# A change to a kernel

A Trainium2 kernel in raw Bass. Each change is traced through the code before it is run; then its result is given, and at the end why.

## The inputs

From the reference program:

~~~python
D_MODEL = 1024
BATCH = 1
SEQ = 256
DEPTH = 2
CONV_CH = D_MODEL // 4
CONV_WIDTH = 31
MOBA_HEADS = 4
MOBA_HEAD_DIM = D_MODEL // 16
MOBA_WIDTH = MOBA_HEADS * MOBA_HEAD_DIM
MOBA_BLOCK = 256
MOBA_TOPK = 3
MOBA_Q_CHUNK = 64
GLA_HEADS = 4
GLA_WIDTH = D_MODEL // 2
GLA_DV = GLA_WIDTH // GLA_HEADS
GLA_DK = GLA_DV // 2
GLA_GATE_RANK = 16
GLA_TAU = 16.0
GLA_CHUNK = 32
MIX_WIDTH = CONV_CH + MOBA_WIDTH + GLA_WIDTH
D_FF = 2816
FFN_CONV_WIDTH = 3
NORM_EPS = 1e-6
NEG_INF = -1e30
COL_A = 2 * CONV_CH
COL_B = 3 * MOBA_WIDTH
COL_C_Q = GLA_HEADS * GLA_DK
COL_C_K = GLA_HEADS * GLA_DK
COL_C_V = GLA_WIDTH
COL_C_G = GLA_GATE_RANK
COL_C_R = GLA_WIDTH
COL_C = COL_C_Q + COL_C_K + COL_C_V + COL_C_G + COL_C_R
IN_COLS = COL_A + COL_B + COL_C
CTX_LEN = 256
GRID_W = 64
HEAD_DIM = 64
N_HEADS = D_MODEL // HEAD_DIM
NA_HEADS = N_HEADS // 2
WA_HEADS = N_HEADS - NA_HEADS
WA_KV_HEADS = max(1, WA_HEADS // 4)
NA_KH = 8
NA_KW = 16
WA_WINDOW = 128
WA_BLOCK = 128
N_MOD = 9
def setup_inputs(seed=0):
    out = dict(first_inputs(seed))
    for name, value in second_inputs(seed + 1).items():
        if name != "x":
            out[name + "_2"] = value
    return out
def setup_inputs(seed=0):
    import zlib
    import numpy as np
    out = dict(_drawn_inputs(seed))
    spreads = {}
    factors = {'conv_b': 2.856,
     'conv_ln_b': 5.712,
     'ffn_conv_b': 2.914,
     'b_ada_2': 2.778,
     'norm_g_2': 8.0,
     'qk_norm_g_2': 8.0,
     'na_rpb_2': 8.0,
     'wa_sink_2': 8.0}
    for name, (base, spread) in spreads.items():
        noise = np.random.default_rng([zlib.crc32(name.encode()), seed]).standard_normal(out[name].shape)
        drawn = base * np.exp(spread * noise) if base else spread * noise
        out[name] = __import__('jax').numpy.asarray(drawn.astype(out[name].dtype))
    for name, factor in factors.items():
        out[name] = (out[name] * factor).astype(out[name].dtype)
    return out
~~~

## The kernel

This version passes the check below. Parts that the changes do not touch are left out, as marked.

~~~python
from contextlib import ExitStack
import numpy as np
import concourse.bass as bass
from concourse import mybir
F32 = mybir.dt.float32
F32R = mybir.dt.float32r
BF16 = mybir.dt.bfloat16
I32 = mybir.dt.int32
ALU = mybir.AluOpType
ACT = mybir.ActivationFunctionType
AX = mybir.AxisListType
P = 128
D = 1024
KT = D // P
SEQ = 256
# ... lines 16 to 18 left out
FT = FF // P
PAIRS = FT // 2
# ... lines 21 to 30 left out
GROUPS = ((0, 6), (6, 11))
# ... lines 32 to 74 left out
        self.l, self.blk, self.m0, self.pairs, self.ffn = l, blk, m0, pairs, ffn
def make_plan():
    blocks = []
    total = dict(u=0)
    def add(kind, units, **kw):
        blocks.append(Block(kind, units, total["u"], **kw))
        total["u"] += units
    def ffn(l, blk, groups, which=0):
# ... lines 83 to 97 left out
def first_unit(kind, l, blk=0):
# ... lines 99 to 108 left out
    def __init__(self, s, kind, steps, count, solo, ring, fresh, l=0, blk=0, which=0, ffn=0, old=None, kv_only=False,
                 late=False, proj=None, side=0, mate=None):
        self.s, self.kind, self.steps = s, kind, steps
        self.solo, self.ring, self.fresh = solo, ring, fresh
        self.l, self.blk, self.which, self.ffn, self.old, self.kv_only = l, blk, which, ffn, old, kv_only
        self.late, self.proj, self.side, self.mate = late, proj, side, mate
# ... lines 115 to 120 left out
        self.tok = count["tok"]
# ... lines 122 to 126 left out
        self.hr = count["hr"]
        self.pair = count["pair"]
# ... lines 129 to 131 left out
class Old:
    def __init__(self, s, ring, tok, gate, side=0, place=None, both=None):
        self.s, self.ring, self.tok, self.gate, self.side, self.place, self.both = s, ring, tok, gate, side, place, both
G = None
# ... lines 136 to 146 left out
def make_streams():
    count = {s: dict(tok=0, v=0, upd=0, sq=0, rs=0, sc=0, hr=0, pair=0, grp=0, qk=0, nm=0) for s in "AB"}
    stages = dict(A=[], B=[])
    mode = dict(A=None, B=None)
    side = dict(A=0, B=1)
    both = {}
    def add(s, kind, steps, solo, more, **kw):
        c = count[s]
        mixing = kind == "mix1" or (kind == "norm" and kw["blk"] == 1 and kw["which"] == 0)
        ring = 4 if solo and not mixing else 2
        st = Stage(s, kind, steps, c, solo, ring, mode[s] is not None and mode[s] != ring,
                   side=side[s], **kw)
        mode[s] = ring
        stages[s].append(st)
        c["v"] += sum(u is not None for u in steps)
        for name, n in more.items():
            c[name] += n
        return st
    def norm(s, solo, blk, which, l, old):
        add(s, "norm", [G, G, G, G], solo, dict(tok=1, upd=1 if old else 0, sq=3, rs=1, sc=8, hr=8, nm=1), l=l,
            blk=blk, which=which, old=old)
    def ffn(s, solo, l, blk, which):
        steps = []
        for a, b in GROUPS:
            steps += [up_unit(l, blk, which, m, q) for m in range(a, b)
                      for q in ((0, 2, 1, 3) if blk == 1 and m == 0 else range(4))]
            steps += [down_unit(l, blk, which, half, j) for half in range(2) for j in range(a, b)]
        tok = count[s]["tok"] + PAIRS + 2 * len(GROUPS) - 1
        if blk == 2 and not solo:
            stages[s][-1].place = 1 if s == "A" else None
            if s == "A":
                st = add(s, "ffnj", steps, solo, dict(tok=PAIRS + 2 * len(GROUPS), pair=PAIRS), l=l, blk=blk, ffn=which)
                both[l, which] = st
                old = Old(s, 2, tok, (l, 2 * which), st.side, 0, tok)
            else:
                mate = both[l, which]
                st = add(s, "ffnb", steps[:LEAD] + steps[-TAIL:], solo, dict(tok=1), l=l, blk=blk, ffn=which, mate=mate)
                mate.mate = st
                old = Old(s, 2, st.tok, (l, 2 * which), mate.side, 1, mate.tok + PAIRS + 2 * len(GROUPS) - 1)
# ... lines 186 to 191 stand in the diff
        u0 = first_unit("in1", l)
        o0 = first_unit("out", l, 1)
        steps = [G if u is G else u0 + u for u in MIX1_UNITS]
        steps += [G] * 6
        steps += [G if u is G else o0 + u for u in MIX1_OUT]
        tok = count["A"]["tok"] + 8
        add("A", "mix1", steps, True, dict(tok=9, sq=3, rs=3, hr=4, grp=4), l=l)
        return Old("A", 2, tok, None)
    def in2(s, l, solo, kv_only, late=False):
# ... lines 201 to 203 left out
        if kv_only:
            steps = ka + [va[0], G, va[1], G, va[2], va[3]] + [kv[0], kv[1], G, G]
        else:
            steps = qa + [ka[0], G, ka[1], G, ka[2], ka[3]] + [va[0], G, va[1], G, va[2], va[3]] + kv
# ... lines 208 to 211 left out
    def att2(s, l, solo, proj):
        add(s, "att2", [G] * (19 if solo else 3 * 18), solo, dict(tok=16 + proj.late, grp=16), l=l, proj=proj)
    def out2(s, l, solo):
# ... lines 215 to 247 left out
        self.g, self.final, self.ada = None, False, 0
# ... lines 249 to 259 left out
def make_order():
    todo = {s: weave([Visit(s, st, i, u) for st in STAGES[s] for i, u in enumerate(st.steps)]) for s in "AB"}
    joint = next(i for i, v in enumerate(todo["A"]) if not v.stage.solo)
    shared = {v.unit for v in todo["B"] if v.unit is not None}
# ... lines 264 to 306 left out
    at = {}
# ... lines 308 to 314 left out
        v.final = v.s == "B" or v.unit not in shared
# ... lines 316 to 327 left out
        st = v.stage
# ... lines 329 to 352 left out
    def __init__(self, i, tok, q, keys, v, scale=1.0, causal=None, bias=None, window=None, sink=None, si=0, yi=0,
                 out=None, dst=None):
        self.i, self.tok, self.q, self.keys, self.v, self.scale = i, tok, q, keys, v, scale
# ... lines 356 to 360 left out
        self.steps = 0
        self.mm = None
# ... lines 363 to 368 left out
class Semaphores:
    def __init__(self, new):
# ... lines 371 to 411 left out
        self.r_act = new("r_act")
        self.r_gain = new("r_gain")
        self.mu = new("mu")
        self.centered = new("centered")
        self.ln_out = new("ln_out")
        self.ln_act = new("ln_act")
# ... lines 418 to 423 stand in the diff
        self.evac = new("evac" + s)
        self.upd = new("upd" + s)
        self.fin = new("fin" + s)
        self.squared = new("squared" + s)
        self.summed = new("summed" + s)
        self.stats = new("stats" + s)
# ... lines 430 to 435 left out
        self.h_ready = new("h_ready" + s)
# ... lines 437 to 439 left out
        self.silued = new("silued" + s)
        self.hid_f32 = new("hid_f32" + s)
        self.hid_hi = new("hid_hi" + s)
        self.hid_ready = new("hid_ready" + s)
# ... lines 444 to 458 left out
        self.name, self.half = name, half
# ... lines 460 to 462 left out
def build_kernel(nc, xT, ctxT, wstream, adastream, par, const, imask, cond, outT):
    with ExitStack() as ctx:
        K = 1024
# ... lines 466 to 469 left out
        def at(name, off, shape, dt=F32, limit=SPACE):
            size = int(np.prod(shape[1:])) * (2 if dt == BF16 else 4)
            assert off + size <= limit - (base - whole), (name, off, size)
            return nc.alloc_sbuf_tensor_at(name, shape, dt, offset=base + off)
# ... lines 474 to 492 left out
        S = Semaphores(lambda name: ctx.enter_context(nc.semaphore(name)))
        A, B = Stream("A", 0), Stream("B", 1)
        streams = dict(A=A, B=B)
        AA, AB = 72 * K + 192, 124 * K + 192
        HJ = at("HJ", 40 * K + 192, [P, 2, 2, KT, SEQ], F32R)
# ... lines 498 to 517 left out
            s.SM = sb("SM" + n, [P, 2, 2])
            s.RI = sb("RI" + n, [P, 2, 2])
            s.ES = sb("ES" + n, [P, 2, 2])
        A.SQ = [at("SQA0", AA + 30 * K, [P, 4, SEQ]), at("SQA1", AA + 34 * K, [P, 4, SEQ])]
        B.SQ = [at("SQB0", AB + 20 * K, [P, 4, SEQ]), at("SQB1", AB, [P, 4, SEQ])]
        A.SG = at("SGA", AA + 28 * K, [P, 2 * SEQ])
# ... lines 524 to 529 stand in the diff
        A.PTS = at("PTSA", AA + 26 * K, [P, 2, 2, 512])
        B.PR = at("PRB", AB + 18 * K, [P, 2, 2, SEQ])
        B.PTS = at("PTSB", AB + 22 * K, [P, 2, 2, SEQ])
        ROT = at("ROT", AA + 34 * K, [P, 4, SEQ])
        ROTK = at("ROTK", AA + 38 * K, [P, SEQ])
        BT = at("BT", AA + 40 * K, [P, 64, 48])
        QK1 = at("QK1", AA, [P, 4, SEQ])
        V1 = at("V1", AA + 4 * K, [P, 2, SEQ])
        SGM = at("SGM", AA + 6 * K, [P, 2, SEQ])
        OM = at("OM", AA + 6 * K, [P, 2, SEQ])
        PR1 = at("PR1", AA + 8 * K, [P, 2, 2, SEQ])
        PTS1 = at("PTS1", AA + 12 * K, [P, 2, 2, SEQ])
        QKG = at("QKG", AA + 16 * K, [P, 4, SEQ])
        KD = at("KD", AA + 20 * K, [P, 2, SEQ])
# ... lines 544 to 567 left out
        def shared(st, n):
            h = 4 * ((st.side + n) % 2)
            return banks[:, h:h + 4, :]
# ... lines 571 to 573 left out
            return glue(g.tok) if st.kind == "mix1" else ps(st, g.tok)
        def group_evac(s, st):
            return S.glue if st.kind == "mix1" else s.sem.evac
# ... lines 577 to 593 left out
        def wait(eng, sem, value):
            if isinstance(value, int) and value <= 0:
                return
            eng.wait_ge(sem, value)
        def up_token(st, i, m):
            first = st.tok + (i and GROUPS[0][1] - GROUPS[0][0] + 2)
# ... lines 600 to 642 left out
        def _(sp):
            half = KT // 2
# ... lines 645 to 681 left out
            sp.dma_start(outT[:, 0:half, :], A.X[:, 0:half, :]).then_inc(S.stored, 16)
            sp.wait_ge(A.sem.upd, st.upd + 1)
            sp.dma_start(outT[:, half:half + 2, :], A.X[:, half:half + 2, :]).then_inc(S.stored, 16)
            sp.wait_ge(A.sem.evac, st.old.tok + 1)
            sp.dma_start(outT[:, half + 2:KT, :], A.X[:, half + 2:KT, :]).then_inc(S.stored, 16)
            sp.wait_ge(S.stored, 48)
        @block.gpsimd
        def _(pool):
# ... lines 690 to 703 left out
            def norm(s, st):
# ... lines 705 to 709 left out
            def final(s, st):
# ... lines 711 to 714 left out
            def mix1(s, st):
# ... lines 716 to 726 left out
            def ffn(s, st):
                for i in range(len(st.steps)):
                    if i == LATE_BIAS and st.blk == 1 and st.l == DEPTH - 1:
                        pool.wait_ge(s.sem.done, st.v)
                        bias_table(0)
                    yield
            def ffnj(s, st):
                for i in range(len(st.steps)):
                    if i == LATE_BIAS and st.l == 0 and st.ffn == 1:
                        pool.wait_ge(s.sem.done, st.v)
                        bias_table(1)
                    yield
            def in2(s, st):
                parts = qk_parts(s, st)
                n = 0
                for u in st.steps:
# ... lines 743 to 747 left out
            def att2(s, st):
                for k in range(len(st.steps)):
                    if st.proj.late and k == 1:
                        root(s, st.proj.rs + 3, 16)
                    yield
# ... lines 753 to 760 stand in the diff
            at_step = {}
            for v in ORDER:
                if v.i == 0:
                    at_step[v.stage] = table[v.stage.kind](streams[v.s], v.stage)
                next(at_step[v.stage])
        @block.tensor
        def _(pe):
            now = Counter()
            def open_token(s, st, tok):
                n = st.ring
                need = tok - n + 1
                if st.fresh and tok < st.tok + n:
                    need = max(need, st.tok)
                    if s is A and st.solo and st.blk == 2:
# ... lines 775 to 777 left out
                wait(pe, s.sem.evac, need)
            def open_glue(n):
                wait(pe, S.glue, n - 1)
            def weights():
                g = now.visit.g
                pe.wait_ge(S.w_lo, g + 1)
                return W_lo[:, g % RAW, :], W_hi[:, g % HIGH, :]
# ... lines 785 to 788 left out
            def plain(s, st, b, q, hw):
                wl, wh = weights()
                for t in range(2):
                    for k in range(4):
                        kt = 4 * (q % 2) + k
                        if t == 0 and q < 2:
                            pe.wait_ge(s.sem.h_ready, hw(kt))
# ... lines 796 to 798 left out
                mm.then_inc(s.sem.done, 1)
            def early(s, st, b, q):
                wl, wh = weights()
# ... lines 802 to 809 left out
                mm.then_inc(s.sem.done, 1)
            def feat(s, st, tok, q, h_need=None, lead=0):
                wl, wh = weights()
                b = blocks(st, tok)
                for t in range(2):
                    for k in range(4):
                        kt = 4 * (q % 2) + k
                        if h_need is not None and t == 0:
                            pe.wait_ge(s.sem.h_ready, h_need(kt))
# ... lines 819 to 821 left out
                mm.then_inc(s.sem.done, 1)
            def token(s, st, tok, q):
                wl, wh = weights()
                o = 256 * (q // 2)
                for tt in range(2):
                    out = ps(st, tok)[:, tt, o:o + 256]
                    tk = slice(P * tt, P * tt + P)
                    for k in range(4):
                        kt = 4 * (q % 2) + k
                        c = slice(256 * k, 256 * k + 256)
                        pe.matmul(out, s.H_lo[:, kt, tk], wh[:, c], start=q == 0 and k == 0, stop=False,
                                  skip_group_check=True)
                        pe.matmul(out, s.H_hi[:, kt, tk], wl[:, c], start=False, stop=False, skip_group_check=True)
                        mm = pe.matmul(out, s.H_hi[:, kt, tk], wh[:, c], start=False, stop=kt == KT - 1,
                                       skip_group_check=True)
                mm.then_inc(s.sem.done, 1)
# ... lines 838 to 852 left out
            def norm_sums(s, st):
                if st.old is not None and st.old.both is not None:
                    pe.wait_ge(A.sem.evac, st.old.both + (s is B))
# ... lines 856 to 868 left out
            def norm(s, st):
# ... lines 870 to 878 left out
            def final(s, st):
# ... lines 880 to 884 left out
            def ffn(s, st):
                tok, pair = st.tok, st.pair
                first = True
                for a, b in GROUPS:
                    for m in range(a, b):
# ... lines 890 to 901 left out
                        first = False
                        tok += 1
                    for half in range(2):
                        open_token(s, st, tok)
                        out = blocks(st, tok)
                        for j in range(a, b):
                            wl, wh = weights()
                            pe.wait_ge(s.sem.hid_ready, pair + j + 1)
# ... lines 910 to 916 left out
                            mm.then_inc(s.sem.done, 1)
# ... lines 918 to 924 left out
            def up_part(s, st, q, first):
                wl, wh = weights()
                p = shared(st, 0)
                hw = s.sem.h_ready
# ... lines 929 to 937 left out
                mm.then_inc(s.sem.done, 1)
            def up_both(st, n, q):
                wl, wh = weights()
# ... lines 941 to 947 left out
                mm.then_inc(A.sem.done, 1)
# ... lines 949 to 951 left out
            def down_both(st, n, j, first, last):
                wl, wh = weights()
                p = shared(st, n)
                for k in range(2):
                    for t in range(4):
                        c = slice(512 * k + P * t, 512 * k + P * t + P)
                        mm = joined(p[:, t, :], wl[:, c], wh[:, c], hidden(j, 1, k), hidden(j, 0, k),
                                    first and k == 0, last and k == 1)
                mm.then_inc(A.sem.done, 1)
            def down_part(s, st, old, j, first, last):
                wl, wh = weights()
                out = blocks(old, old.tok)
                for k in range(2):
                    for t in range(4):
                        c = slice(512 * k + P * t, 512 * k + P * t + P)
                        x = slice(SEQ * k, SEQ * k + SEQ)
# ... lines 968 to 973 stand in the diff
                        pe.wait_ge(A.sem.evac, st.tok)
                    up_part(A, st, q, q == 0)
                    yield
                n, i = 0, LEAD
                for a, b in GROUPS:
# ... lines 979 to 988 left out
                    for half in range(2):
                        pe.wait_ge(A.sem.evac, st.tok + n - 1)
                        for j in range(a, b):
                            pe.wait_ge(A.sem.hid_ready, st.pair + j + 1)
# ... lines 993 to 999 left out
            def ffnb(s, st):
# ... lines 1001 to 1013 left out
            def scores(s, st, g):
# ... lines 1015 to 1019 left out
                for n, k in enumerate(g.keys):
                    for h in range(2):
                        b = slice(64 * h, 64 * h + 64)
                        mm = pe.matmul(p[:, h, SEQ * n:SEQ * n + SEQ], g.q[b], k[b], start=True, stop=True,
                                       skip_group_check=True)
# ... lines 1025 to 1041 left out
            def mix1(s, st):
# ... lines 1043 to 1055 left out
                wl, wh = weights()
                for kt in range(KT):
                    pe.wait_ge(s.sem.h_ready, hw(kt))
# ... lines 1059 to 1061 left out
                mm.then_inc(s.sem.done, 1)
# ... lines 1063 to 1117 left out
                for q in range(2):
                    token(s, st, tok + 5, q)
                    yield
                    if q == 0:
# ... lines 1122 to 1125 left out
                        for tt, pair in ((x, y) for x in range(2) for y in range(2)):
                            o = pair * SEQ + tt * P
                            for h in range(2):
                                pe.matmul(out[:, h, o:o + P], VG[:, tt, 256 * pair + P * h:256 * pair + P * h + P],
                                          AT[:, 4 * h + 2 * tt + pair, :], start=True, stop=False,
                                          skip_group_check=True)
# ... lines 1132 to 1190 left out
                for t in range(2):
                    mm = pe.matmul(ln[:, 1, 0:SEQ], con("mean256", 128), AC[:, t, :], start=t == 0, stop=t == 1,
                                   skip_group_check=True)
# ... lines 1194 to 1294 left out
            def att2(s, st):
# ... lines 1296 to 1300 left out
                def at(k, what):
                    if 0 <= k < n:
                        if s is A and what is scores and k == 8:
                            pe.wait_ge(s.sem.roped, st.l + 1)
                            pe.wait_ge(B.sem.evac, KV_READY[st.l])
                        what(s, st, gs[k])
# ... lines 1307 to 1328 left out
                        at(k - 1, probs_t)
                    yield
                    yield
            def out2(s, st):
                pe.wait_ge(s.sem.evac, st.tok)
# ... lines 1334 to 1340 stand in the diff
            at_step = {}
            for n, v in enumerate(ORDER):
                now.visit = v
                if n == FIRST_STEPS:
                    pe.wait_ge(S.con_in, 16)
                    pe.wait_ge(S.par_in, 16)
                if v.i == 0:
                    at_step[v.stage] = table[v.stage.kind](streams[v.s], v.stage)
                next(at_step[v.stage])
        @block.scalar
        def _(act):
            def split(g):
# ... lines 1353 to 1355 left out
                if g >= HIGH:
                    s, n = FREED[g - HIGH]
                    act.wait_ge(streams[s].sem.done, n)
                act.activation(W_hi[:, g % HIGH, :], W_raw[:, g % RAW, :], ACT.Copy).then_inc(S.w_hi, 1)
            def evacuated(s, tok):
                wait(act, s.sem.evac, tok)
            def squares(s, st):
# ... lines 1363 to 1376 left out
                elif st.old.both is not None:
                    act.wait_ge(A.sem.evac, st.old.both)
# ... lines 1379 to 1401 left out
            def norm(s, st):
# ... lines 1403 to 1408 left out
                if st.early is not None:
                    act.wait_ge(s.sem.spread, st.rs + 1)
                    act.activation(ROOT[:, :], ps(st, norm_token(st))[:, 1, 0:SEQ], ACT.Copy).then_inc(S.root_out, 1)
                for part in range(2):
                    for kt in range(4 * part, 4 * part + 4):
                        act.wait_ge(s.sem.scaled, st.sc + kt + 1)
                        if st.blk == 1:
                            act.activation(s.H_hi[:, kt, :], s.TMP[:, kt, :], ACT.Copy).then_inc(s.sem.h_hi, 1)
# ... lines 1417 to 1420 left out
            def final(s, st):
# ... lines 1422 to 1425 left out
            def ffn(s, st):
                for i, (a, b) in enumerate(GROUPS):
                    v = st.v + (i and 6 * (GROUPS[0][1] - GROUPS[0][0]))
                    for n in range(6 * (b - a)):
                        m, j = n // 4 - 1, n % 4
                        if 0 <= m < b - a:
                            p = blocks(st, up_token(st, i, m))
                            pair = st.pair + a + m
                            if j == 0:
                                if st.early is not None and a + m == 0:
                                    act.wait_ge(S.rooted, st.early + 1)
                                else:
                                    act.wait_ge(s.sem.done, v + 4 * m + 4)
                                if st.blk == 1:
                                    o = _par[f"ffn_conv{st.l}"] + 16 * (a + m)
                                    wait(act, s.sem.hid_f32, pair)
# ... lines 1442 to 1447 left out
                                else:
                                    wait(act, s.sem.hid_f32, pair)
                                    act.activation(s.SG[:, :].rearrange("p (a b) -> p a b", a=2), p[:, 0:2, :],
                                                   ACT.Silu).then_inc(s.sem.silued, 1)
                            if j == 1 and st.blk == 1:
                                act.wait_ge(s.sem.conv2, 2 * pair + 1)
                                act.activation(s.SG[:, :], flat(U[:, 0:2, :]), ACT.Silu).then_inc(s.sem.silued, 1)
                            if j == 2:
# ... lines 1456 to 1461 stand in the diff
                n = 0
                for i, (a, b) in enumerate(GROUPS):
                    v = st.v + (i and 6 * (GROUPS[0][1] - GROUPS[0][0]))
                    for k in range(0 if i else LEAD + 1, 6 * (b - a)):
                        m, j = k // 4 - 1, k % 4
                        if 0 <= m < b - a:
                            pair = st.pair + a + m
                            if j == 0:
                                act.wait_ge(s.sem.done, v + 4 * m + 4)
                                wait(act, s.sem.hid_f32, pair)
                                act.activation(SGJ[:, :, :], shared(st, a + m + 2 * i)[:, 0:2, :], ACT.Silu)\
                                   .then_inc(s.sem.silued, 1)
                            if j == 2:
                                act.wait_ge(s.sem.hid_f32, pair + 1)
                                o = 4 * SEQ * m
                                act.activation(HIDJ[:, :, o:o + 2 * SEQ], HFJ[:, :, o + 2 * SEQ:o + 4 * SEQ], ACT.Copy)\
                                   .then_inc(s.sem.hid_hi, 1)
# ... lines 1479 to 1500 left out
            def y_part(s, st, g):
                act.wait_ge(s.sem.pv, g.i + 1)
                act.activation(s.H_hi[g.out], ps(st, g.tok)[:, 0, 0:P], ACT.Copy).then_inc(s.sem.y_hi, 1)
            def mix1(s, st):
                l, tok, v, n0 = st.l, st.tok - 1, st.v, GLUE * st.l + 1
                gs = groups1(st)
                def done(n):
                    act.wait_ge(s.sem.done, v + n)
# ... lines 1509 to 1518 left out
                act.activation(GG[0:16, :], ps(st, tok + 1)[0:16, 0, 0:SEQ], ACT.Copy).then_inc(s.sem.evac, 1)
# ... lines 1520 to 1539 left out
                act.activation(QKG[:, :, :], blocks(st, tok + 2)[:, :, :], ACT.Copy).then_inc(s.sem.evac, 1)
# ... lines 1541 to 1546 left out
                act.activation(VG[:, :, :], ps(st, tok + 3)[:, :, :], ACT.Copy).then_inc(s.sem.evac, 1)
# ... lines 1548 to 1550 left out
                act.activation(KDT[:, :, :], glue_blocks(n0 + 1)[:, 0:2, :], ACT.Copy).then_inc(S.glue, 1)
# ... lines 1552 to 1609 left out
                for half in range(2):
                    act.wait_ge(S.mix_y, 3 * l + 1 + half)
                    x = slice(4 + 2 * half, 6 + 2 * half)
                    act.activation(s.H_hi[:, x, :], s.TMP[:, x, :], ACT.Copy).then_inc(S.mix_hi, 1)
# ... lines 1614 to 1631 left out
                act.activation(s.H_hi[:, 0:2, :], s.TMP[:, 0:2, :], ACT.Copy).then_inc(S.mix_hi, 1)
                yield
                act.wait_ge(S.mix_y, 3 * l + 3)
                act.activation(s.H_hi[:, 2:4, :], s.TMP[:, 2:4, :], ACT.Copy).then_inc(S.mix_hi, 1)
# ... lines 1636 to 1640 left out
            def in2(s, st):
# ... lines 1642 to 1647 left out
                before = 0
# ... lines 1649 to 1661 left out
            def att2(s, st):
                gs = groups2(s, st)
                n = len(gs)
                def at(k, what, *more):
                    if 0 <= k < n:
                        what(s, st, gs[k], *more)
# ... lines 1668 to 1686 left out
                    yield
                    if s is A:
                        at(k, exp_half, 0)
                        at(k - 1, y_part)
                        at(k, exp_half, 1)
                    yield
# ... lines 1693 to 1700 stand in the diff
                if 1 <= n <= AHEAD:
                    split(n - 1)
                if n == FIRST_STEPS:
                    act.wait_ge(S.con_in, 16)
                    act.wait_ge(S.par_in, 16)
                if v.final:
                    split(v.g + AHEAD)
                if v.i == 0:
                    at_step[v.stage] = table[v.stage.kind](streams[v.s], v.stage)
                next(at_step[v.stage])
                if not conditioned and v.stage.kind == "mix1":
                    act.wait_ge(S.cond_in, 16)
                    act.activation(SC[:, :, :], SC[:, :, :], ACT.Silu).then_inc(S.cond_ready, 1)
                    conditioned = True
        @block.vector
        def _(dve):
            count = Counter()
            ada_count = Counter()
            def step(ins):
                count.steps += 1
                ins.then_inc(S.dve_step, 1)
                dve.wait_ge(S.dve_step, count.steps)
            def split(g):
# ... lines 1724 to 1726 left out
                dve.tensor_tensor(W_lo[:, g % RAW, :], W_raw[:, g % RAW, :], W_hi[:, g % HIGH, :].bitcast(F32),
                                  ALU.subtract).then_inc(S.w_lo, 1)
            def ada():
# ... lines 1730 to 1733 left out
                wait(dve, S.mod_sums, t)
# ... lines 1735 to 1756 left out
            def variance(s, rs, src, n, size, eps):
                dve.wait_ge(s.sem.stats, rs + 1)
                dve.tensor_scalar(s.V_[:, 0:n], src, 1.0 / size, eps, ALU.mult, ALU.add).then_inc(s.sem.var, 1)
# ... lines 1760 to 1765 left out
            def release(sem, value, evac, tok):
                dve.wait_ge(sem, value)
                wait(dve, evac, tok)
                dve.sem_inc(evac, 1)
            def update_half(s, b, gate, m, hb):
                kt = 4 * m + 2 * hb
                if gate is None:
                    a = dve.tensor_tensor(s.X[:, kt:kt + 2, :], b[:, 2 * hb:2 * hb + 2, :], s.X[:, kt:kt + 2, :],
                                          ALU.add)
                else:
                    l, w = gate
                    for t in range(2):
                        a = dve.scalar_tensor_tensor(s.X[:, kt + t, :], b[:, 2 * hb + t, :],
                                                     GATE[:, l, w, kt + t, s.half:s.half + 1], s.X[:, kt + t, :],
                                                     ALU.mult, ALU.add)
                return a
            def update(s, st, gate, tok, m, done):
                dve.wait_ge(s.sem.done, done)
                wait(dve, s.sem.evac, tok)
                update_half(s, blocks(st, tok), gate, m, 0)
                update_half(s, blocks(st, tok), gate, m, 1).then_inc(s.sem.evac, 1)
            def update_both(st, gate, n, m, done):
                dve.wait_ge(A.sem.done, done)
# ... lines 1789 to 1822 left out
            def norm(s, st):
# ... lines 1824 to 1837 left out
                def low(kt):
# ... lines 1839 to 1845 left out
                    a.then_inc(s.sem.h_ready, 1)
                if st.blk == 2:
                    dve.wait_ge(S.gain_ready, 3 * st.l + st.which + 1)
# ... lines 1849 to 1851 left out
                else:
                    dve.wait_ge(S.root_out, st.early + 1)
                    root = ROOT[:, :]
                    if st.which == 0:
                        release(S.root_out, st.early + 1, s.sem.evac, tok)
# ... lines 1857 to 1863 left out
                for kt in range(5, KT):
                    scale(kt)
                    if kt == KT - 1 and st.early is None:
                        release(s.sem.scaled, st.sc + KT, s.sem.evac, tok)
# ... lines 1868 to 1870 left out
            def final(s, st):
# ... lines 1872 to 1882 left out
                release(s.sem.fin, 1, s.sem.evac, st.tok)
                yield
            def ffn(s, st):
                gate = None if st.blk == 1 else (st.l, 2 * st.ffn)
                for i, (a, b) in enumerate(GROUPS):
                    first = st.tok + (i and GROUPS[0][1] - GROUPS[0][0] + 2)
                    v = st.v + (i and 6 * (GROUPS[0][1] - GROUPS[0][0]))
                    for n in range(6 * (b - a)):
# ... lines 1891 to 1895 left out
                        if 0 <= m < b - a:
# ... lines 1897 to 1901 left out
                            if j == 0 and st.blk == 1:
# ... lines 1903 to 1912 left out
                                wait(dve, s.sem.evac, tok)
# ... lines 1914 to 1917 left out
                                release(s.sem.conv2, 2 * pair + 2, s.sem.evac, tok)
                                if a + m == 0:
                                    release(S.root_out, st.early + 1, s.sem.evac, tok + 1)
                            if j == 1:
                                dve.wait_ge(s.sem.silued, pair + 1)
                                out = s.HF[:, m, 1, :]
                                if st.blk == 1:
                                    dve.tensor_tensor(out, s.SG[:, :], flat(U[:, 2:4, :]), ALU.mult)\
                                       .then_inc(s.sem.hid_f32, 1)
                                else:
                                    dve.tensor_tensor(out.rearrange("p (a b) -> p a b", a=2),
                                                      s.SG[:, :].rearrange("p (a b) -> p a b", a=2), p[:, 2:4, :],
                                                      ALU.mult).then_inc(s.sem.hid_f32, 1)
                                    release(s.sem.hid_f32, pair + 1, s.sem.evac, tok)
                            if j == 2:
                                dve.wait_ge(s.sem.hid_hi, pair + 1)
# ... lines 1934 to 1939 stand in the diff
                    yield
                for i, (a, b) in enumerate(GROUPS):
                    first = i and GROUPS[0][1] - GROUPS[0][0] + 2
                    v = st.v + (i and 6 * (GROUPS[0][1] - GROUPS[0][0]))
                    for k in range(0 if i else LEAD + 1, 6 * (b - a)):
                        m, j = k // 4 - 1, k % 4
                        if k == 0 and i:
                            update_both(st, gate, first - 1, 1, v)
                        if k == 5 * (b - a):
                            update_both(st, gate, first + b - a, 0, v + k)
                        if 0 <= m < b - a:
                            pair = st.pair + a + m
                            o = 4 * SEQ * m
                            if j == 1:
                                dve.wait_ge(s.sem.silued, pair + 1)
# ... lines 1955 to 1957 left out
                                dve.tensor_tensor(out, split3(SGJ[:, :, :]), split3(p[:, 2:4, :]), ALU.mult)\
                                   .then_inc(s.sem.hid_f32, 1)
                                release(s.sem.hid_f32, pair + 1, s.sem.evac, st.tok + first + m)
                            if j == 2:
                                dve.wait_ge(s.sem.hid_hi, pair + 1)
                                dve.tensor_tensor(HIDJ[:, :, o + 2 * SEQ:o + 4 * SEQ], HFJ[:, :, o + 2 * SEQ:o + 4 * SEQ],
                                                  HIDJ[:, :, o:o + 2 * SEQ].bitcast(F32), ALU.subtract)\
                                   .then_inc(s.sem.hid_ready, 1)
                        yield
            def plain(s, st):
# ... lines 1968 to 2005 left out
            def result(s, st, g):
                if g.out is None:
                    dve.wait_ge(s.sem.pv, g.i + 1)
                    wait(dve, group_evac(s, st), g.tok)
                    dve.tensor_copy(g.dst, group_ps(st, g)[:, 0, 0:P]).then_inc(group_evac(s, st), 1)
                else:
                    dve.wait_ge(s.sem.y_hi, g.yi + 1)
                    wait(dve, s.sem.evac, g.tok)
                    dve.tensor_tensor(s.H_lo[g.out], ps(st, g.tok)[:, 0, 0:P], s.H_hi[g.out].bitcast(F32),
                                      ALU.subtract).then_inc(s.sem.evac, 1)
            def mix1(s, st):
# ... lines 2017 to 2335 left out
            def att2(s, st):
# ... lines 2337 to 2340 left out
                def at(k, what):
                    if 0 <= k < n:
                        what(s, st, gs[k])
# ... lines 2344 to 2377 left out
            def out2(s, st):
                for n in range(8):
                    if n == 7:
                        update(s, st, (st.l, 1), st.tok, 0, st.v + 6)
                    yield
# ... lines 2383 to 2390 stand in the diff
            for n, v in enumerate(ORDER):
                if 2 <= n < 2 + AHEAD:
                    split(n - 2)
                if n == FIRST_STEPS:
                    dve.wait_ge(S.par_in, 16)
                    dve.wait_ge(S.con_in, 16)
                    for l in range(DEPTH):
                        o = _par[f"sink{l}"]
                        step(dve.tensor_scalar(NS[:, l, :], PAR[:, o:o + 8], -1.0, None, ALU.mult))
                copy_first = v.stage.kind == "in2" and v.i in COPY_FIRST
                if v.final and not copy_first:
                    split(v.g + AHEAD)
                if v.i == 0:
                    at_step[v.stage] = table[v.stage.kind](streams[v.s], v.stage)
# ... lines 2405 to 2435 left out
    for half in range(2):
# ... lines 2437 to 2465 left out
        for half in range(2):
# ... lines 2467 to 2471 left out
    at = [0]
# ... lines 2473 to 2480 left out
    for st in PLAN:
# ... lines 2482 to 2535 left out
~~~

## The check

Each version is built for the chip and then run in the instruction-level simulator with its race detector on. The run must end, and the outputs must be finite and agree with the reference within bounds. A version can fail by a data race, a semaphore race, a deadlock, NaN or inf, wrong values, a read of memory that it has not written, or a refusal by the build. The simulator fills memory that was never written with NaN and refuses most reads of bytes that still belong to an earlier tile.

## Change 1, to the kernel above

~~~diff
--- before.py
+++ after.py
@@ -186,6 +186,12 @@
             stages[s][-1].end = old
             side[s] = 1 - side[s]
             return old
+        if blk == 2:
+            before = stages[s][-1]
+            side[s] = 1 - before.tok % 4 // 2
+            add(s, "ffns", steps, solo, dict(tok=PAIRS + 2 * len(GROUPS), pair=PAIRS), l=l, blk=blk, ffn=which)
+            stages[s][-1].end = Old(s, 2, tok, (l, 2 * which), side[s], 0)
+            return stages[s][-1].end
         add(s, "ffn", steps, solo, dict(tok=PAIRS + 2 * len(GROUPS), pair=PAIRS), l=l, blk=blk, ffn=which)
         return Old(s, 4 if solo else 2, tok, None if blk == 1 else (l, 2 * which))
     def mix1(l):
@@ -418,6 +424,8 @@
         self.mix_y = new("mix_y")
         self.mix_hi = new("mix_hi")
         self.og = new("og")
+        self.gate_sum = new("gate_sum")
+        self.corr_out = new("corr_out")
 class StreamSemaphores:
     def __init__(self, new, s):
         self.done = new("done" + s)
@@ -524,6 +532,7 @@
         B.SG = at("SGB", AB + 24 * K, [P, 2 * SEQ])
         H0_hi, H0_lo = B.H_hi, B.H_lo
         SGJ = at("SGJ", AA + 24 * K, [P, 2, 2 * SEQ])
+        CORR = at("CORR", AA + 30 * K, [P, 4, SEQ])
         ROOT = at("ROOT", AB, [P, SEQ])
         U = at("U", AA + 24 * K, [P, 4, SEQ])
         A.PR = at("PRA", AA + 18 * K, [P, 2, 2, 512])
@@ -753,8 +762,8 @@
             def plain(s, st):
                 for _ in st.steps:
                     yield
-            table = dict(norm=norm, final=final, mix1=mix1, ffn=ffn, ffnj=ffnj, ffnb=plain, in2=in2, att2=att2, out2=plain,
-                         end=plain)
+            table = dict(norm=norm, final=final, mix1=mix1, ffn=ffn, ffnj=ffnj, ffnb=plain, ffns=plain, in2=in2, att2=att2,
+                         out2=plain, end=plain)
             pool.memset(EXPO[:, :], -0.5).then_inc(S.expo_ready, 1)
             pool.memset(AT[:, :, :], 0.0).then_inc(S.at_zero, 1)
             pool.wait_ge(S.expo_ready, 1)
@@ -968,6 +977,48 @@
                         mm = three(out[:, t, :], wl[:, c], wh[:, c], s.HID[:, j, 1, x], s.HID[:, j, 0, x],
                                    first and k == 0 and t % 2 == 0, last and k == 1)
                 mm.then_inc(s.sem.done, 1)
+            def doubled(bank, wl, wh, pair, start, stop):
+                pe.matmul(bank[:, 0:SEQ], wl, pair[:, 0, :], start=start, stop=False, skip_group_check=True)
+                return pe.matmul(bank.rearrange("p (s n) -> p s n", s=2), wh, pair, start=False, stop=stop,
+                                 skip_group_check=True)
+            def ffns(s, st):
+                n = 0
+                for a, b in GROUPS:
+                    for m in range(a, b):
+                        wait(pe, s.sem.evac, st.tok + n - 1)
+                        p = shared(st, n)
+                        for q in range(4):
+                            wl, wh = weights()
+                            for t in range(2):
+                                for k in range(4):
+                                    kt = 4 * (q % 2) + k
+                                    if n == 0 and t == 0 and q < 2:
+                                        pe.wait_ge(s.sem.h_ready, st.hr - 8 + kt + 1)
+                                    c = slice(256 * k + P * t, 256 * k + P * t + P)
+                                    mm = doubled(p[:, 2 * (q // 2) + t, :], wl[:, c], wh[:, c], HJ[:, s.half, :, kt, :],
+                                                 kt == 0, kt == 7)
+                            mm.then_inc(s.sem.done, 1)
+                            yield
+                        n += 1
+                    for half in range(2):
+                        pe.wait_ge(s.sem.evac, st.tok + n - 1)
+                        p = shared(st, n)
+                        for j in range(a, b):
+                            pe.wait_ge(s.sem.hid_ready, st.pair + j + 1)
+                            if b == PAIRS and half:
+                                down_part(s, st, st.end, j - a, j == a, j == b - 1)
+                                yield
+                                continue
+                            wl, wh = weights()
+                            for k in range(2):
+                                for t in range(4):
+                                    c = slice(512 * k + P * t, 512 * k + P * t + P)
+                                    x = slice(SEQ * k, SEQ * k + SEQ)
+                                    mm = doubled(p[:, t, :], wl[:, c], wh[:, c], s.HID[:, j - a, :, x],
+                                                 j == a and k == 0, j == b - 1 and k == 1)
+                            mm.then_inc(s.sem.done, 1)
+                            yield
+                        n += 1
             def ffnj(s, st):
                 for q in range(LEAD):
                     if q == 2:
@@ -1334,7 +1385,7 @@
                 yield from out_units(s, st, st.tok, range(8), None)
             def end(s, st):
                 yield
-            table = dict(norm=norm, final=final, mix1=mix1, ffn=ffn, ffnj=ffnj, ffnb=ffnb, in2=in2, att2=att2, out2=out2,
+            table = dict(norm=norm, final=final, mix1=mix1, ffn=ffn, ffnj=ffnj, ffnb=ffnb, ffns=ffns, in2=in2, att2=att2, out2=out2,
                          end=end)
             pe.wait_ge(S.head_in, 32)
             pe.wait_ge(S.at_zero, 1)
@@ -1456,6 +1507,24 @@
                                 act.wait_ge(s.sem.hid_f32, pair + 1)
                                 act.activation(s.HID[:, m, 0, :], s.HF[:, m, 1, :], ACT.Copy).then_inc(s.sem.hid_hi, 1)
                         yield
+            def ffns(s, st):
+                for i, (a, b) in enumerate(GROUPS):
+                    v = st.v + (i and 6 * (GROUPS[0][1] - GROUPS[0][0]))
+                    for k in range(6 * (b - a)):
+                        m, j = k // 4 - 1, k % 4
+                        if 0 <= m < b - a:
+                            pair = st.pair + a + m
+                            if j == 0:
+                                act.wait_ge(s.sem.done, v + 4 * m + 4)
+                                wait(act, s.sem.hid_f32, pair)
+                                act.activation(CORR[:, :, :], shared(st, a + m + 2 * i)[:, :, SEQ:2 * SEQ], ACT.Copy)\
+                                   .then_inc(S.corr_out, 1)
+                                act.wait_ge(S.gate_sum, a + m + 1)
+                                act.activation(SGJ[:, 1, :], SGJ[:, 0, :], ACT.Silu).then_inc(s.sem.silued, 1)
+                            if j == 2:
+                                act.wait_ge(s.sem.hid_f32, pair + 1)
+                                act.activation(s.HID[:, m, 0, :], s.HF[:, m, 1, :], ACT.Copy).then_inc(s.sem.hid_hi, 1)
+                        yield
             def ffnj(s, st):
                 for _ in range(LEAD + 1):
                     yield
@@ -1693,8 +1762,8 @@
             def plain(s, st):
                 for _ in st.steps:
                     yield
-            table = dict(norm=norm, final=final, mix1=mix1, ffn=ffn, ffnj=ffnj, ffnb=plain, in2=in2, att2=att2, out2=plain,
-                         end=plain)
+            table = dict(norm=norm, final=final, mix1=mix1, ffn=ffn, ffnj=ffnj, ffnb=plain, ffns=ffns, in2=in2, att2=att2,
+                         out2=plain, end=plain)
             at_step = {}
             conditioned = False
             for n, v in enumerate(ORDER):
@@ -1934,6 +2003,47 @@
                                 dve.tensor_tensor(s.HID[:, m, 1, :], s.HF[:, m, 1, :], s.HID[:, m, 0, :].bitcast(F32),
                                                   ALU.subtract).then_inc(s.sem.hid_ready, 1)
                         yield
+            def ffns(s, st):
+                gate = (st.l, 2 * st.ffn)
+                def both(x):
+                    return x[:, :, 0:SEQ], x[:, :, SEQ:2 * SEQ]
+                def update_sides(n, m, done):
+                    dve.wait_ge(s.sem.done, done)
+                    dve.wait_ge(s.sem.evac, st.tok + n)
+                    for part in both(shared(st, n)):
+                        if m is not None:
+                            update_half(s, part, gate, m, 0)
+                            a = update_half(s, part, gate, m, 1)
+                    a.then_inc(s.sem.evac, 1)
+                for i, (a, b) in enumerate(GROUPS):
+                    first = i and GROUPS[0][1] - GROUPS[0][0] + 2
+                    v = st.v + (i and 6 * (GROUPS[0][1] - GROUPS[0][0]))
+                    for k in range(6 * (b - a)):
+                        m, j = k // 4 - 1, k % 4
+                        if k == 0 and i:
+                            update_sides(first - 1, 1, v)
+                        if k == 5 * (b - a):
+                            update_sides(first + b - a, 0, v + k)
+                        if 0 <= m < b - a:
+                            pair = st.pair + a + m
+                            p = shared(st, first + m)
+                            gates = SGJ[:, :, :].rearrange("p s (t n) -> p s t n", t=2)
+                            out = s.HF[:, m, 1, :].rearrange("p (t n) -> p t n", t=2)
+                            if j == 0:
+                                dve.wait_ge(S.corr_out, a + m + 1)
+                                wait(dve, s.sem.silued, pair)
+                                dve.tensor_tensor(gates[:, 0, :, :], p[:, 0:2, 0:SEQ], CORR[:, 0:2, :], ALU.add)\
+                                   .then_inc(S.gate_sum, 1)
+                                step(dve.tensor_tensor(out, p[:, 2:4, 0:SEQ], CORR[:, 2:4, :], ALU.add))
+                                release(S.gate_sum, a + m + 1, s.sem.evac, st.tok + first + m)
+                            if j == 1:
+                                dve.wait_ge(s.sem.silued, pair + 1)
+                                dve.tensor_tensor(out, out, gates[:, 1, :, :], ALU.mult).then_inc(s.sem.hid_f32, 1)
+                            if j == 2:
+                                dve.wait_ge(s.sem.hid_hi, pair + 1)
+                                dve.tensor_tensor(s.HID[:, m, 1, :], s.HF[:, m, 1, :], s.HID[:, m, 0, :].bitcast(F32),
+                                                  ALU.subtract).then_inc(s.sem.hid_ready, 1)
+                        yield
             def ffnj(s, st):
                 gate = (st.l, 2 * st.ffn)
                 for _ in range(LEAD + 1):
@@ -2383,8 +2493,8 @@
             def end(s, st):
                 finish_update(s, st)
                 yield
-            table = dict(norm=norm, final=final, mix1=mix1, ffn=ffn, ffnj=ffnj, ffnb=plain, in2=in2, att2=att2, out2=out2,
-                         end=end)
+            table = dict(norm=norm, final=final, mix1=mix1, ffn=ffn, ffnj=ffnj, ffnb=plain, ffns=ffns, in2=in2, att2=att2,
+                         out2=out2, end=end)
             dve.wait_ge(S.x_in, 32)
             dve.wait_ge(S.head_in, 32)
             at_step = {}
~~~

### Trace

1. The diff, hunk by hunk.
 - `make_streams`: a `blk == 2` ffn not taken by the joint branch becomes stage `ffns`. `side[s]` is recomputed. An `Old(..., 2, tok, gate, side, 0)` is its end.
 - Semaphores: `gate_sum` and `corr_out` are added.
 - Buffers: `CORR` at AA+30K, [P,4,256] fp32, 4 KiB.
 - Pool, Act and `out2`/`end` tables: `ffns` is registered.
 - PE: `doubled` and `ffns` use `shared(st, n)`, whole 512-column banks, and `down_part` for the last half.
 - Act: `ffns` writes `CORR`, `SGJ[:,1]` and `HID[:,m,0]`.
 - DVE: `ffns` writes `SGJ[:,0]`, `HF[:,m,1]`, `HID[:,m,1]` and `s.X`, and raises `gate_sum`, `hid_f32`, `hid_ready` and `evac`.

2. Does `doubled` accumulate correctly? With `start`, the first matmul clears the written-bits of the whole 2 KiB bank and writes columns 0:256. The second, `start=False`, covers 0:512. It adds on 0:256 (bits set) and overwrites on 256:512 (bits clear). Later calls add on all 512. So columns 0:256 hold wl·hi + wh·hi, and 256:512 hold wh·lo. For HID, index 0 is the hi part, written by `ACT.Copy`, and index 1 is the lo part. The order of the two axes of size 2 in `HJ` is set in lines left out. Output is 512 fp32, exactly one bank, which is legal.

3. PSUM tokens. PAIRS is 11 and the groups are 6 and 5. So n = 0..5 are pairs, 6 and 7 downs, 8..12 pairs, 13 and 14 downs. Token n takes banks of half `(side+n)%2`, all four for n = 0..13. At n=0 the wait is evac ≥ st.tok-1, so everything before the norm's token is free. The norm's own slot lies in half `before.tok%4//2`, and side is the other half. At n=1 the wait is evac ≥ st.tok, which frees the norm's token. At n=8, evac ≥ st.tok+7 frees n=6. At n=14, evac ≥ st.tok+13 frees n=12. The ring holds.

4. Could the next stage overwrite n=13? A ring-4 token st.tok+15 asks only for evac ≥ st.tok+12, while n=13 is freed at st.tok+14. If a norm follows, its sums have to read squares of the updated X, and X's half m=0 is complete only with that evacuation. The exact wait in `squares` stands in lines left out, so the printed code suggests closure but does not prove it.

5. The evac numbering on DVE. In group 0, k=4 releases st.tok+0 and k=24 releases st.tok+5. k=30 calls `update_sides(6, 0, v+30)`: 24 up units plus 6 down units, evac at st.tok+6. Group 1, k=0: `update_sides(7, 1, v)` with evac at st.tok+7. Pairs release 8..12. k=25 calls `update_sides(13, 0, v+25)`: 20+5 units. All counts agree.

6. `CORR` overlaps `SQA0` at AA+30K..34K. The PE reads `SQ` in the norm before its up units; Act writes `CORR` only after `done >= v+4`, later in the PE queue. For reuse at pair 1, Act waits `hid_f32 >= pair`. The DVE multiply behind that increment comes after `gate_sum` and after the second add, whose completion `step` waits for. That ordering is complete.

7. `SGJ`. DVE rewrites half 0 after `silued >= pair`, so Act has read it. Act rewrites half 1 after `hid_f32 >= pair`. `gate_sum` goes 1..11 and matches `a + m + 1` if the stage occurs once. The caller is in lines left out; a second such stage would make those waits stale.

8. `out` is `HF[:, m, 1, :]`. The write at j=0 follows `corr_out`, itself after `done >= v+4m+4`. In group 1 that `v` includes all group 0 downs, so the PE's reads of the slot are over. The j=1 multiply reads `out` after `step` waited on the write. Bank use is also apart: Act reads the four banks, raises `corr_out`, and only then DVE reads them.

9. Is there a cycle? At k=4, Act raises `corr_out`, then waits for `gate_sum`. DVE at k=4 needs `corr_out` and the previous pair's `silued`, nothing later from Act. Weight splits precede the stage step on both engines. No loop appears.

10. Now `update_sides`:
 ```
 for part in both(shared(st, n)):
     update_half(s, part, gate, m, 0)
     a = update_half(s, part, gate, m, 1)
 a.then_inc(s.sem.evac, 1)
 ```
 For n=6, m=0, part 0 issues four `scalar_tensor_tensor` instructions writing X[0], X[1], X[2], X[3] as gate·bank + X. Part 1 then issues four more that read and write the same X[0]..X[3]. Instruction 5 reads X[0], written by instruction 1. Is there any wait between?

11. `update_half` holds none, the loop holds none, and only instruction 8 increments a semaphore. The waits on `done` and `evac` both stand before instruction 1. So eight instructions make four read-after-write pairs (and write-after-write pairs) on X with nothing waited for. In the printed `update`, by contrast, the four instructions touch four different X slices.

12. Does DVE queue order close this? The Trainium skill's VectorE page says that the drain does not make a same-engine read-after-write safe, and that a semaphore is treated as needed. It also reports that one intervening DVE op removed the stale read on silicon, and here three intervene. So the numbers may well come out right. That is an observation of timing, not an ordering edge. This kernel's own code treats completion as unordered: `step` increments and waits after a single instruction, and `release` waits on an increment DVE itself made before signalling. A detector that asks for a semaphore would see none on this pair.

13. The same gap repeats at n=7 (X[4]..X[7]) and n=13 (X[0]..X[3]), on every schedule. Between the n=6 and n=13 updates the `evac` wait covers DVE's own earlier increment, so only the pairs inside one call are open.

14. Remaining operands: each DVE instruction takes one PSUM tensor input, with `CORR` or X in SBUF. Act copies from PSUM to SBUF in fp32. Both are legal.

15. Weighing. The PSUM ring, `CORR`, `SGJ` and the counts close on printed lines if the stage occurs once. The hi/lo axis of `HJ` and the wait in `squares` stay unseen. The certain defect is X rewritten in `update_sides` without a wait, first met at n=6. The forecast is a data race on X; the remaining doubt is whether the detector orders DVE instructions by queue alone.

Verdict before the run: it fails with a data race (chance of passing: 21 in 100).

### Result

The version failed with a data race.

~~~text
RaceCondition: Single-core race (core 0)
READ(XA_66) without proper synchronization with prior op WRITE(XA_66) which is DVE instruction #2374, but this READ is only synchronized with DVE instructions through #2369.
Prior Instruction I-25673 : DVE TensorScalarPtr wait:S[evacA]>=164 out=[dt.float32@XA_66_set:[[2048, 128], [1, 256]]] in=[dt.float32@banks_set+2048:[[4096, 128], [1, 256]], dt.float32@GATE_60_set+80:[[96, 128], [1, 1]], dt.float32@XA_66_set:[[2048, 128], [1, 256]]] op0=AluOpType.mult reverse0=False op1=AluOpType.add reverse1=False apply_transpose=False is_tensor_scalar_addr=False is_scalar_tensor_tensor=True is_tensor_tensor_scan=False negate_second_output=False 
Current Instruction I-25677 : DVE TensorScalarPtr out=[dt.float32@XA_66_set:[[2048, 128], [1, 256]]] in=[dt.float32@banks_set+2304:[[4096, 128], [1, 256]], dt.float32@GATE_60_set+80:[[96, 128], [1, 1]], dt.float32@XA_66_set:[[2048, 128], [1, 256]]] op0=AluOpType.mult reverse0=False op1=AluOpType.add reverse1=False apply_transpose=False is_tensor_scalar_addr=False is_scalar_tensor_tensor=True is_tensor_tensor_scan=False negate_second_output=False 
~~~

## Trying a fix

Steps 10 to 13 found it: DVE #2374 (wait evacA>=164) writes XA_66 from banks+2048, and I-25677, from banks+2304, reads that slice, synchronized only through #2369. The repair must complete the first column half before the second starts; `update_sides` serves all three updates.

~~~diff
--- before.py
+++ after.py
@@ -2011,9 +2011,9 @@
                     dve.wait_ge(s.sem.done, done)
                     dve.wait_ge(s.sem.evac, st.tok + n)
-                    for part in both(shared(st, n)):
-                        if m is not None:
-                            update_half(s, part, gate, m, 0)
-                            a = update_half(s, part, gate, m, 1)
-                    a.then_inc(s.sem.evac, 1)
+                    main, correction = both(shared(st, n))
+                    update_half(s, main, gate, m, 0)
+                    step(update_half(s, main, gate, m, 1))
+                    update_half(s, correction, gate, m, 0)
+                    update_half(s, correction, gate, m, 1).then_inc(s.sem.evac, 1)
                 for i, (a, b) in enumerate(GROUPS):
                     first = i and GROUPS[0][1] - GROUPS[0][0] + 2
~~~

`step` waits on the fourth instruction, and in-order completion on DVE covers the three before it, so the second half reads finished slices of X. The `evac` count stays one per call, and `dve_step` takes its value from the shared counter. No memory is added. The remaining risk is a fault hidden until now, in the left-out waits of the following stage or in the last update after `down_part`; neither is indicated by the message. Chance of passing: 84 in 100.

The patched version passed the check.

The run confirms that one wait between the column halves ends the race in all three updates; the patched version was not run on a chip. The patch cures the fault. "The repair must complete the first column half" is too strong: each X slice needs only its own first write complete. The dropped `if m is not None` is inert, since the calls pass 0 or 1.

## Why change 1 failed

The rule that decides the case comes from the message and from this kernel's own `step`: queue order on DVE does not order a read after a write to the same bytes; a semaphore wait on the write, or on a later compute instruction of that engine, does. Before the change, each printed `update` touched each X slice once, so its instructions needed no wait between them.

On a chip, the Trainium skill (VectorE) measured stale same-engine reads between consecutive operations and found one intervening operation enough; here three intervene. Harm is therefore unlikely, though this pair was not run on a chip.

The trace in hindsight. The forecast was right, by the right cause. Steps 10 and 11 decided it. Recounted: tokens n = 0 to 14, updates at `v+30`, `v` and `v+25`, and three instructions between the first and fifth all hold.

Step 14 is false in "each DVE instruction takes one PSUM tensor input": the j = 1 multiply and the j = 2 subtract take none; the legality conclusion stands.

The result settles step 15's doubt whether queue order counts for the detector: it does not. Steps 2, 4 and 7 left the axis order of `HJ`, the wait in `squares` and the number of `ffns` stages to unprinted lines. The patched version leaves these unchanged and passes, so they caused no failure in the simulator.

To carry over. When a VectorE instruction reads bytes that an earlier VectorE instruction wrote, as when an in-place update is split into two passes over the same slices, look for a wait or an explicit drain before the read that covers that write, for instance a semaphore wait on the write itself or on a later compute instruction of the engine; queue order alone does not satisfy the checker.
